# A change to a kernel

A Trainium2 kernel in raw Bass for eight cores. Each change is traced through the code before it is run; then its result is given, and at the end why.

## The inputs

From the reference program:

~~~python
D_MODEL = 1024
BATCH = 1
SEQ = 1024
DEPTH = 2
N_A_LAYERS = DEPTH // 2
N_B_LAYERS = DEPTH - N_A_LAYERS
HG_HEADS = 8
HG_DK = 128
HG_DV = D_MODEL // HG_HEADS
HG_KEY_WIDTH = HG_HEADS * HG_DK
HG_VAL_WIDTH = HG_HEADS * HG_DV
HG_CHUNK = 64
SWA_Q_HEADS = 16
SWA_KV_HEADS = 4
SWA_GROUP = SWA_Q_HEADS // SWA_KV_HEADS
SWA_HEAD_DIM = 64
SWA_WIDTH = SWA_Q_HEADS * SWA_HEAD_DIM
SWA_KV_WIDTH = SWA_KV_HEADS * SWA_HEAD_DIM
WINDOW = 128
SWA_BLOCK = WINDOW
MEM_TOKENS = 256
MEM_HEADS = 4
MEM_HEAD_DIM = 128
MEM_WIDTH = MEM_HEADS * MEM_HEAD_DIM
ROPE_THETA = 10000.0
NORM_EPS = 1e-6
A_IN_SPLITS = (HG_KEY_WIDTH, HG_KEY_WIDTH, HG_VAL_WIDTH, HG_VAL_WIDTH, MEM_WIDTH, MEM_WIDTH)
B_IN_SPLITS = (SWA_WIDTH, SWA_WIDTH, MEM_WIDTH, MEM_WIDTH)
A_IN_WIDTH = sum(A_IN_SPLITS)
B_IN_WIDTH = sum(B_IN_SPLITS)
A_OUT_WIDTH = HG_VAL_WIDTH + MEM_WIDTH
B_OUT_WIDTH = SWA_WIDTH + MEM_WIDTH
kernel_name = "yoco_hgrn2_swa_sink_memory_trunk"
_drawn_inputs = setup_inputs
def setup_inputs(seed: int = 0) -> dict:
    key = jax.random.key(seed)
    ks = jax.random.split(key, 20)
    def nrm(k, shape, scale):
        return jax.random.normal(k, shape, jnp.float32) * scale
    x = nrm(ks[0], (BATCH, SEQ, D_MODEL), 1.0)
    mem = nrm(ks[1], (BATCH, MEM_TOKENS, D_MODEL), 1.0)
    offsets = jax.random.randint(ks[2], (BATCH, 1), 0, 4096, dtype=jnp.int32)
    positions = offsets + jnp.arange(SEQ, dtype=jnp.int32)[None, :]
    return {
        "x": x,
        "mem": mem,
        "positions": positions,
        "pre_norm_g": 1.0 + nrm(ks[3], (DEPTH, D_MODEL), 0.02),
        "post_norm_g": 1.0 + nrm(ks[4], (DEPTH, D_MODEL), 0.02),
        "mem_norm_g": 1.0 + nrm(ks[5], (DEPTH, D_MODEL), 0.02),
        "w_mem_kv": nrm(ks[6], (DEPTH, D_MODEL, 2 * MEM_WIDTH), D_MODEL ** -0.5),
        "a_w_in": nrm(ks[7], (N_A_LAYERS, D_MODEL, A_IN_WIDTH), D_MODEL ** -0.5),
        "a_lb_logits": nrm(ks[8], (N_A_LAYERS + 1, HG_KEY_WIDTH), 0.5),
        "a_out_norm_g": 1.0 + nrm(ks[9], (N_A_LAYERS, HG_VAL_WIDTH), 0.02),
        "a_w_out": nrm(ks[10], (N_A_LAYERS, A_OUT_WIDTH, D_MODEL), A_OUT_WIDTH ** -0.5),
        "kv_norm_g": 1.0 + nrm(ks[11], (D_MODEL,), 0.02),
        "w_kv_shared": nrm(ks[12], (D_MODEL, 2 * SWA_KV_WIDTH), D_MODEL ** -0.5),
        "b_w_in": nrm(ks[13], (N_B_LAYERS, D_MODEL, B_IN_WIDTH), D_MODEL ** -0.5),
        "b_sinks": nrm(ks[14], (N_B_LAYERS, SWA_Q_HEADS), 0.5),
        "b_w_out": nrm(ks[15], (N_B_LAYERS, B_OUT_WIDTH, D_MODEL), B_OUT_WIDTH ** -0.5),
    }
def setup_inputs(seed=0):
    import zlib
    import numpy as np
    out = dict(_drawn_inputs(seed))
    spreads = {}
    factors = {'mem_norm_g': 7.435, 'a_out_norm_g': 10.677, 'kv_norm_g': 17.197, 'b_sinks': 48.527}
    for name, (base, spread) in spreads.items():
        noise = np.random.default_rng([zlib.crc32(name.encode()), seed]).standard_normal(out[name].shape)
        drawn = base * np.exp(spread * noise) if base else spread * noise
        out[name] = __import__('jax').numpy.asarray(drawn.astype(out[name].dtype))
    for name, factor in factors.items():
        out[name] = (out[name] * factor).astype(out[name].dtype)
    return out
~~~

## The kernel

This version passes the check below. Parts that the changes do not touch are left out, as marked.

~~~python
from contextlib import ExitStack
import numpy as np
import concourse.bass as bass
from concourse import mybir
F32 = mybir.dt.float32
F32R = mybir.dt.float32r
I32 = mybir.dt.int32
U8 = mybir.dt.uint8
ACT = mybir.ActivationFunctionType
ALU = mybir.AluOpType
AX = mybir.AxisListType
CORES = 8
P = 128
D = 1024
SEQ = 1024
KB = D // P
# ... lines 17 to 19 left out
HALF = 512
# ... lines 21 to 24 left out
OB = 12
GROUPS = 4
DH = 64
# ... lines 28 to 30 left out
SWA_SCALE = float(DH) ** -0.5
NEG = -1e38
PI = float(np.pi)
SLOTS = 6
MORE_SLOTS = 8
WIDER = 60
WARM = 14
SEGMENTS = ((slice(0, 2), 0, HALF),)
BANKS = 4
CHUNK_UNITS = 4
STAGES = (("f0", 1, 6, 4), ("q", 2, 2, 4), ("v0", 1, 8, 4), ("f1", 1, 8, 4), ("v1", 1, 8, 4), ("mq", 1, 2, 4),
          ("gm", 1, 2, 4), ("mk0", 1, 2, 4), ("mv0", 1, 2, 4), ("g", 2, 2, 4), ("out0", 2, 2, 6), ("mk1", 1, 2, 4),
          ("bq0", 1, 1, 4), ("kv", 1, 2, 4), ("bq1", 1, 1, 4), ("bmq", 1, 1, 4), ("mv1", 1, 2, 4), ("bg", 2, 1, 4), ("bgm", 1, 1, 4),
          ("out1", 2, 1, 6))
SOURCES = {"q": ("a_in", 0), "f0": ("a_in", 2), "f1": ("a_in", 3), "v0": ("a_in", 4), "v1": ("a_in", 5),
           "g": ("a_in", 6), "mq": ("a_in", 8), "gm": ("a_in", 9), "out0": ("a_out", 0), "mk0": ("mem_kv", 0),
           "mv0": ("mem_kv", 1), "mk1": ("mem_kv", 2), "mv1": ("mem_kv", 3), "kv": ("kv", 0), "bq0": ("b_in", 0),
           "bq1": ("b_in", 1),
           "bg": ("b_in", 2), "bmq": ("b_in", 4), "bgm": ("b_in", 5), "out1": ("b_out", 0)}
LATE = (0, 1, 2, 3, 8, 9, 10, 11, 4, 5, 6, 7)
LAST = ((0, 0, 8), (1, 0, 8), (0, 8, 12), (1, 8, 12))
def plan():
    job, unit, units = {}, {}, []
    j = 0
    for name, chunks, blocks, per in STAGES:
        job[name], unit[name] = j, len(units)
        j += chunks * blocks
        src, first = SOURCES[name]
        if name == "out1":
            units += [(src, ch * per + k // 2) for ch, lo, hi in LAST for k in range(lo, hi, 2)]
            continue
        for c in range(chunks):
            units += [(src, (first + c) * per + k // 2) for k in (LATE if name == "out0" else range(2 * per)) if k % 2 == 0]
    return job, unit, units
JOB, UNIT, UNITS = plan()
def slot(u):
# ... lines 67 to 74 stand in the diff
        def sem(name):
            return ctx.enter_context(nc.semaphore(name))
        base = -(-nc.sbuf_base // 64) * 64
        small = [base]
        W0 = 6
        def at(name, kb, shape, dt=F32):
            offset = base + int(kb * 1024)
            assert offset + int(np.prod(shape[1:])) * 4 <= nc.sbuf_usable_end, name
            return nc.alloc_sbuf_tensor_at(name, shape, dt, offset=offset)
# ... lines 84 to 103 left out
        freq = keep("freq", [P, DH // 2])
        pos_i = keep("pos_i", [P, 2], I32)
        pos = keep("pos", [P, 2])
        rope_c = keep("rope_c", [P, 2, DH // 2])
        rope_s = keep("rope_s", [P, 2, DH // 2])
        rope_k = keep("rope_k", [P, 2, DH // 2])
        rope_i = keep("rope_i", [P, 2, DH // 2], I32)
# ... lines 111 to 128 left out
        sinv = keep("sinv", [P, 16])
        starts = [W0 + 8 * i for i in range(SLOTS)] + [W0 + 8 * SLOTS, W0 + 8 * SLOTS + 12]
        w_hi = [at(f"w_hi{i}", a, [P, 2, HALF], F32R) for i, a in enumerate(starts)]
        w_raw = [at(f"w_raw{i}", a + 4, [P, 2, HALF]) for i, a in enumerate(starts)]
        w_lo = [at(f"w_lo{i}", a + 4, [P, 2, HALF], F32R) for i, a in enumerate(starts)]
        XA = W0 + 8 * SLOTS
# ... lines 135 to 148 left out
        A3 = A2 + 32
# ... lines 150 to 153 left out
        QE = at("QE", A3 + 24, [P, 4, HALF])
        level_f = [at("level_f0", A1 + 22.25, [P, LEVELS - 1, P // 2]), at("level_f1", A1 + 17, [P, LEVELS - 1, P // 2])]
        PT = at("PT", A3 + 16, [P, 4, 2, P])
        PT2 = at("PT2", A1 + 12, [P, 4, P])
        ST = at("ST", A1 + 14, [P, 4, P])
        O = at("O", A3 + 24, [P, 2, D])
# ... lines 160 to 163 left out
        OHI = at("OHI", XA, [P, OB, 2 * P], F32R)
        OLO = at("OLO", XA + 12, [P, OB, 2 * P], F32R)
        VM = at("VM", XA + 8, [P, 2, HALF])
        KMT = at("KMT", XA + 20, [P, 2, HALF])
        XT = at("XT", XA + 24, [P, 2, D])
        MHI = at("MHI", A2, [P, KB, MT], F32R)
        MLO = at("MLO", A2 + 8, [P, KB, MT], F32R)
        M = at("M", A2 + 16, [P, 2, D])
        MT0 = at("MT0", A1 + 4, [P, KB, MT])
        PM = at("PM", A2 + 24, [P, 2, MH, MT])
        KT = at("KT", A3, [P, MH, MT])
        MQ = at("MQ", A3 + 4, [P, MH, 2 * P])
        PTM = at("PTM", A3 + 8, [P, 2, MH, 2, P])
        post_row = at("post_row", XA + 32, [P, D])
        YT = at("YT", XA + 36, [P, D])
        HN = at("HN", XA + 40, [P, 2, D])
# ... lines 180 to 183 left out
        KV = at("KV", XA + 40, [P, 2, HALF])
        KR = at("KR", XA + 38, [P, 2, 2 * P])
        RK = at("RK", XA + 36, [P, 2, 2 * P])
        GB = at("GB", A1, [P, D + HALF])
        QR = at("QR", A1 + 6, [P, 2, 4, 2, DH])
        RQ = at("RQ", A1 + 10, [P, 2, HALF])
        QT = at("QT", A1 + 14, [P, 2, 4, P])
        KTZ = at("KTZ", A1 + 18, [P, 2, 2, 2 * P])
        SM = at("SM", A3 + 8, [P, 2, 4, 2, 2 * P])
        PTS = at("PTS", A2, [P, 2, 4, 2, 2, P])
        MQB0 = at("MQB0", XA + 44, [P, HALF])
        GEB = at("GEB", XA + 46, [P, HALF])
        MQB = at("MQB", A3 + 4, [P, MH, P])
# ... lines 197 to 202 stand in the diff
        YB = at("YB", XA + 60, [P, D])
        Z = ctx.enter_context(nc.psum_tensor("Z", [P, BANKS, HALF], F32))
        S = ctx.enter_context(nc.psum_tensor("S", [P, BANKS, HALF], F32))
        s_pre, s_first, s_const = sem("s_pre"), sem("s_first"), sem("s_const")
        s_x_in = [sem(f"s_x_in{k}") for k in range(KB)]
        s_mem_in, s_memt_in, s_xt_in, s_post_in, s_out = sem("s_mem_in"), sem("s_memt_in"), sem("s_xt_in"), sem("s_post_in"), sem("s_out")
        s_w_in = [sem(f"s_w_in{i}") for i in range(MORE_SLOTS)]
        s_w_first, s_w_hi_half, s_w_lo_half = sem("s_w_first"), sem("s_w_hi_half"), sem("s_w_lo_half")
        s_x_first, s_xhi_half, s_xlo_half = sem("s_x_first"), sem("s_xhi_half"), sem("s_xlo_half")
        s_w_hi, s_w_lo, s_w_used = (sem(n) for n in ("s_w_hi", "s_w_lo", "s_w_used"))
        s_job = sem("s_job")
        s_job_read = [sem(f"s_job_read{b}") for b in range(BANKS)]
        s_side = sem("s_side")
        s_side_read = [sem(f"s_side_read{b}") for b in range(BANKS)]
        s_act_step = sem("s_act_step")
        s_dve_step = sem("s_dve_step")
        s_set = sem("s_set")
        s_lb_diff, s_lb_exp, s_lb = sem("s_lb_diff"), sem("s_lb_exp"), sem("s_lb")
        s_rope_arg, s_rope = sem("s_rope_arg"), sem("s_rope")
        s_xhi, s_xlo, s_xsq, s_xacc, s_r, s_rt = (sem(n) for n in ("s_xhi", "s_xlo", "s_xsq", "s_xacc", "s_r", "s_rt"))
        s_qe, s_qclamp, s_qsig, s_q = (sem(n) for n in ("s_qe", "s_qclamp", "s_qsig", "s_q"))
        s_fe, s_fclamp, s_fsig, s_fk, s_flf, s_fcum, s_fdec, s_kd = (
            sem(n) for n in ("s_fe", "s_fclamp", "s_fsig", "s_fk", "s_flf", "s_fcum", "s_fdec", "s_kd"))
        s_dif, s_dec, s_hat, s_qc, s_osq, s_rn = (sem(n) for n in ("s_dif", "s_dec", "s_hat", "s_qc", "s_osq", "s_rn"))
        s_ge, s_gclamp, s_gsig, s_gate, s_minv = (
            sem(n) for n in ("s_ge", "s_gclamp", "s_gsig", "s_gate", "s_minv"))
        s_mr, s_mhi, s_mlo, s_mmax = (sem(n) for n in ("s_mr", "s_mhi", "s_mlo", "s_mmax"))
# ... lines 230 to 235 stand in the diff
        def strided(ap, offset, *dims):
            return bass.AP(tensor=ap.tensor, offset=ap.offset + offset, ap=[list(ap.ap[0])] + [list(d) for d in dims])
        def early(b):
            return T[:, 0, b].rearrange("p s h t -> p (s h t)")
        def late(b):
# ... lines 241 to 243 left out
        class Steps:
            def __init__(self, eng, semaphore):
                self.eng, self.sem, self.n = eng, semaphore, 0
            def add(self, ins):
                ins.then_inc(self.sem, 1)
                self.n += 1
            def wait(self):
                self.eng.wait_ge(self.sem, self.n)
# ... lines 252 to 263 left out
        def bank(j):
            return Z[:, j % BANKS, :]
        def job_full(eng, j):
            eng.wait_ge(s_job, j + 1)
        def job_read(ins, j):
            ins.then_inc(s_job_read[j % BANKS], 1)
        def job_taken(eng, j):
            eng.wait_ge(s_job_read[j % BANKS], j // BANKS + 1)
# ... lines 272 to 275 left out
        def f_full(eng, h, half):
            if h == 2:
                side_full(eng, ("f2", half))
# ... lines 279 to 293 left out
        def side(name):
            return S[:, side_use[name] % BANKS, :]
        def side_full(eng, name):
            eng.wait_ge(s_side, side_use[name] + 1)
        def side_read(ins, name):
            ins.then_inc(s_side_read[side_use[name] % BANKS], 1)
        def side_taken(eng, *names):
            for name in names:
                eng.wait_ge(s_side_read[side_use[name] % BANKS], side_use[name] // BANKS + 1)
# ... lines 303 to 305 left out
        def _(pe):
            mm = nc.tensor.matmul
# ... lines 308 to 314 left out
            def turn(name, blocks, wait):
                wait()
                out = begin(name)
                for i, b in enumerate(blocks):
                    ins = nc.tensor.transpose(out[:, i * P:(i + 1) * P], b, ident[:, :])
                ins.then_inc(s_side, 1)
# ... lines 321 to 378 left out
                def work():
                    turn(("rt", half), [R[:, half * HALF + c:half * HALF + c + P] for c in range(0, HALF, P)],
                         lambda: (pe.wait_ge(s_r, half + 1), pe.wait_ge(s_first, 16 * 2)))
# ... lines 382 to 439 left out
                def work():
                    for part, tbs in enumerate((range(4), range(4, PB))):
                        turn(("kd", h, part), [KP[h % 2][:, tb * P:(tb + 1) * P] for tb in tbs],
                             lambda: pe.wait_ge(s_kd, h + 1))
                return work
            def diagonal(b, w):
                def work():
                    pe.wait_ge(s_fk, 4 * b + 4)
                    pe.wait_ge(s_q, 2 * b + 2)
                    out = begin(("dg", b, w))
                    for i in range(4):
                        ins = mm(out[:, i * P:(i + 1) * P], T[:, w, b, 0, i, :], T[:, 1 - w, b, 1, i, :], start=True, stop=True)
                    ins.then_inc(s_side, 1)
                return work
            def level(b, l):
                def work():
                    e = E2[l % 3]
                    pe.wait_ge(s_hat, LEVELS * b + l + 1)
                    out = begin(("lv", b, l))
                    for i in range(4):
                        ins = mm(out[:, i * P:(i + 1) * P], e[:, 0, i, :], e[:, 1, i, :], start=True, stop=True)
                    ins.then_inc(s_side, 1)
                return work
            def turned_values(b):
                def work():
                    job_taken(pe, JOB[f"v{b}"] + TB - 1)
                    pe.wait_ge(s_flip, 1)
                    out = begin(("vr", b))
                    mm(out, flip[:, :], VW[:, 1, b * HALF:(b + 1) * HALF], start=True, stop=True).then_inc(s_side, 1)
                return work
            def state(b):
                def work():
                    for tb in range(PB):
                        job_taken(pe, JOB[f"v{b}"] + tb)
                    side_taken(pe, *[("kd", 4 * b + i, part) for i in range(4) for part in range(2)])
                    out = begin(("st", b))
                    for i in range(4):
                        for tb in range(PB):
                            ins = mm(out[:, i * P:(i + 1) * P], KDT[:, i, tb, :], VP[:, tb, i * P:(i + 1) * P],
                                     start=(tb == 0), stop=(tb == PB - 1))
                    ins.then_inc(s_side, 1)
                return work
            def mix(b, w):
                def work():
                    for tb in range(PB, TB):
                        job_taken(pe, JOB[f"v{b}"] + tb)
                    side_taken(pe, ("lv", b, LEVELS - 2), ("lv", b, LEVELS - 1), ("st", b))
                    if w:
                        side_taken(pe, ("vr", b))
                    pe.wait_ge(s_qc, b + 1)
                    out = begin(("o", b, w))
                    for i in range(4):
                        h = 4 * b + i
                        o = out[:, i * P:(i + 1) * P]
                        mm(o, PT[:, i, w, :], VW[:, w, h * P:(h + 1) * P], start=True, stop=False)
                        if w == 1:
                            mm(o, PT2[:, i, :], VW[:, 0, h * P:(h + 1) * P], start=False, stop=False)
                        ins = mm(o, T[:, 1, b, 1 - w, i, :], ST[:, i, :], start=False, stop=True)
                    ins.then_inc(s_side, 1)
# ... lines 499 to 514 left out
                def work():
                    turn(("mq", i), [MQT0[:, w, (2 * i + h) * P:(2 * i + h + 1) * P] for h in range(2) for w in range(2)],
                         lambda: (job_taken(pe, JOB["mq"]), job_taken(pe, JOB["mq"] + 1)))
                return work
            def km_turn(layer, i):
                def work():
                    turn(("km", layer, i), [KMT[:, mb, (2 * i + h) * P:(2 * i + h + 1) * P]
                                            for h in range(2) for mb in range(2)],
                         lambda: (job_taken(pe, JOB[f"mk{layer}"]), job_taken(pe, JOB[f"mk{layer}"] + 1)))
                return work
            def mem_scores(w, i):
                def work():
                    side_taken(pe, ("km", w // 2, i), ("mqb",) if w == 2 else ("mq", i))
                    out = begin(("ms", w, i))
                    for a in range(2):
                        h = 2 * i + a
                        q = MQB[:, h, :] if w == 2 else MQ[:, h, w * P:(w + 1) * P]
                        ins = mm(out[:, a * MT:(a + 1) * MT], q, KT[:, h, :], start=True, stop=True)
                    ins.then_inc(s_side, 1)
                return work
            def mem_turn(w, i):
                def work():
                    p = PMB if w == 2 else PM[:, w]
                    turn(("mp", w, i), [p[:, 2 * i + a, k * P:(k + 1) * P] for a in range(2) for k in range(2)],
                         lambda: side_taken(pe, ("ms", w, i)))
                return work
            def mem_mix(w):
                def work():
                    side_taken(pe, ("mp", w, 0), ("mp", w, 1))
                    for mb in range(2):
                        job_taken(pe, JOB[f"mv{w // 2}"] + mb)
                    out = begin(("mo", w))
                    for h in range(MH):
                        for k in range(2):
                            p = PTMB[:, h, k, :] if w == 2 else PTM[:, w, h, k, :]
                            ins = mm(out[:, h * P:(h + 1) * P], p, VM[:, k, h * P:(h + 1) * P], start=(k == 0), stop=(k == 1))
                    ins.then_inc(s_side, 1)
                return work
            def o_turn(i):
                def work():
                    src = [O[:, w, (2 * i + k) * P:(2 * i + k + 1) * P] if i < 4 else
                           OM[:, w, (2 * (i - 4) + k) * P:(2 * (i - 4) + k + 1) * P] for k in range(2) for w in range(2)]
                    turn(("oT", i), src, lambda: side_taken(pe, ("mo", 0), ("mo", 1)) if i >= 4 else pe.wait_ge(s_gate, 2 + 2 * (i // 2)))
                return work
            def pair(name, lhs_hi, lhs_lo, between, ready=None, ch=0, units=4, order=range(KB)):
                jobs([(JOB[name] + 2 * ch + w, win(lhs_hi, w), win(lhs_lo, w)) for w in range(2)], UNIT[name] + units * ch,
# ... lines 561 to 569 left out
            pair("g", *xw, {3: [mem_turn(0, 0)], 4: [mem_turn(0, 1)], 6: [mem_turn(1, 0)], 7: [mem_turn(1, 1)]})
            pair("g", *xw, {1: [mem_mix(0)], 2: [mem_mix(1)], 4: [o_turn(4)], 5: [o_turn(5)], 6: [o_turn(0)], 7: [o_turn(1)]}, ch=1)
            pair("out0", OHI, OLO, {6: [o_turn(2)], 7: [o_turn(3)]}, ready=lambda k: side_taken(pe, ("oT", k // 2)), units=6,
                 order=LATE)
            for w in (1, 0):
                jobs([(out0_job(w, 1), win(OHI, w), win(OLO, w))], UNIT["out0"] + 6, last=(w == 0), order=LATE)
            def h_turn(w, i):
                def work():
                    turn(("h", w, i), [HN[:, w, (4 * i + k) * P:(4 * i + k + 1) * P] for k in range(4)],
                         lambda: pe.wait_ge(s_hn, 2 - w))
# ... lines 580 to 582 left out
            def k_turn():
                turn(("k",), [KR[:, w, a * P:(a + 1) * P] for a in range(2) for w in range(2)], lambda: pe.wait_ge(s_kr, 2))
            def bq_turn(ch):
                def work():
                    turn(("bq", ch), [QR[:, ch, i].rearrange("p o d -> p (o d)") for i in range(4)],
                         lambda: pe.wait_ge(s_qr, ch + 1))
                return work
            def scores(ch, i):
                def work():
                    side_taken(pe, ("k",), ("bq", ch))
                    out = begin(("sc", ch, i))
                    mm(out, QT[:, ch, i, :], KTZ[:, ch].rearrange("p o k -> p (o k)"), start=True, stop=True).then_inc(s_side, 1)
                return work
            def p_turn(ch, i):
                def work():
                    turn(("sp", ch, i), [SM[:, ch, i, o, k * P:(k + 1) * P] for o in range(2) for k in range(2)],
                         lambda: pe.wait_ge(s_sexp, ch + 1))
                return work
            def swa_mix(ch):
# ... lines 602 to 622 stand in the diff
                jobs([(JOB[name] + ch, own(BHI), own(BLO))], UNIT[name] + 4 * ch, between=between, ready=ready)
            s_, p_ = scores, p_turn
            single("bq0", 0, {1: [h_turn(0, 0)], 2: [h_turn(0, 1)]}, ready=lambda k: pe.wait_ge(s_blo, k + 1))
            pair("kv", KHI, KLO, {}, ready=lambda k: side_taken(pe, ("h", 1, k // 4), ("h", 0, k // 4)))
            single("bq1", 0, {1: [bq_turn(0)], 3: [km_turn(1, 0)], 4: [km_turn(1, 1)], 7: [k_turn]})
            single("bmq", 0, {1: [s_(0, 0)], 2: [s_(0, 1)], 4: [s_(0, 2)], 5: [s_(0, 3)], 7: [bq_turn(1)]})
            pair("mv1", MHI, MLO, {0: [mqb_turn], 1: [s_(1, 0)], 2: [s_(1, 1)], 3: [s_(1, 2)], 4: [s_(1, 3)], 5: [p_(0, 0)], 6: [p_(0, 1)],
# ... lines 630 to 636 stand in the diff
            for ch, lo, hi in LAST:
# ... lines 638 to 644 stand in the diff
                    ins = mm(out, OBLO[:, k, :], wh, start=False, stop=(k == OB - 1))
                    if k == OB - 1:
                        ins.then_inc(s_job, 1)
                    elif k % 2:
# ... lines 649 to 660 stand in the diff
                             t["x0"][:, k // 2, :, k % 2, :].rearrange("a p n -> p a n")).then_inc(s_x_in[k], 16)
            src, i = UNITS[0]
            sp.dma_start(x_raw[:, 0, 0:HALF], t["x0"][0, 0, :, 0, :]).then_inc(s_x_first, 16)
            sp.dma_start(w_raw[0][:, 0, :], t[src][i][:, 0, :]).then_inc(s_w_first, 16)
            sp.dma_start(x_raw[:, 0, HALF:], t["x0"][1, 0, :, 0, :]).then_inc(s_x_in[0], 16)
            load_x(1)
            sp.dma_start(w_raw[0][:, 1, :], t[src][i][:, 1, :]).then_inc(s_w_in[0], 16)
# ... lines 668 to 671 left out
            for dst, src in ((lb2[:, :, :], "lb"), (ident[:, :], "ident")):
                sp.dma_start(dst, t[src]).then_inc(s_first, 16)
            load(4)
            load(5)
            sp.wait_ge(s_zero, 1)
            for l in range(LEVELS - 1):
                half = 1 << l
                sp.dma_start(level_f[1][half:P, l, :], t["level"][0:P - half, l, :]).then_inc(s_const, 16)
            for dst, src in ((level_f[0][:, :, :], t["level"]), (window[:, :], t["window"]), (mem_col[:, :, :], t["memg"]),
                             (kv_col[:, :], t["kvg"]), (out_col[:, :], t["outg"]),
                             (sinks[:, :], t["sinks"].to_broadcast([P, 16])),
                             (freq[:, :], t["freq"].to_broadcast([P, DH // 2])), (pos_i[:, :], t["pos"])):
                sp.dma_start(dst, src).then_inc(s_const, 16)
            for u in range(6, len(UNITS)):
                if u == UNIT["g"] + 6:
                    sp.dma_start(XT[:, :, :], t["xt"]).then_inc(s_xt_in, 16)
                if u == UNIT["gm"] + 2:
                    sp.wait_ge(s_job, JOB["v1"] + TB)
                    side_full(sp, ("st", 1))
                    sp.dma_start(MT0[:, :, :], t["memt"]).then_inc(s_memt_in, 16)
                if u == UNIT["mk0"]:
                    sp.dma_start(M[:, :, :], t["mem"]).then_inc(s_mem_in, 16)
                if u == UNIT["out0"] + 6:
                    sp.wait_ge(s_job, JOB["g"] + 4)
                    sp.dma_start(post_row[:, :], t["post"][0:1, :].to_broadcast([P, D])).then_inc(s_post_in, 16)
                if u == UNIT["bg"]:
                    sp.wait_ge(s_job, JOB["kv"] + 2)
                    sp.dma_start(post_row1[:, :], t["post"][1:2, :].to_broadcast([P, D])).then_inc(s_post_in, 16)
                load(u)
            for ch in range(2):
                sp.wait_ge(s_h, 3 + ch)
                sp.dma_start(t["out"][:, ch * HALF:(ch + 1) * HALF], YB[:, ch * HALF:(ch + 1) * HALF]).then_inc(s_out, 16)
            sp.wait_ge(s_out, 32)
        @block.scalar
        def _(act):
            A = nc.scalar.activation
            steps = Steps(act, s_act_step)
# ... lines 709 to 715 stand in the diff
                A(out, out, ACT.Exp, scale=-0.5).then_inc(signal, 1)
            def token_rms(half):
                side_full(act, ("ss", half))
                r = R[:, half * HALF:(half + 1) * HALF]
                side_read(A(r, side(("ss", half)), ACT.Ln, scale=1.0 / D, bias=eps_c[:, :]), ("ss", half))
                side_taken(act, ("ss", half))
                A(r, r, ACT.Exp, scale=-0.5).then_inc(s_r, 1)
            def x_high(k):
                act.wait_ge(s_x_in[k], 16)
                A(XS[:, :, 0, k, :], x_raw[:, k, :].rearrange("p (a n) -> p a n", a=2), ACT.Copy, scale=pre_col[:, 0, k:k + 1])\
# ... lines 726 to 732 left out
            A(XS[:, 0, 0, 0, :], x_raw[:, 0, 0:HALF], ACT.Copy, scale=pre_col[:, 0, 0:1]).then_inc(s_xhi_half, 1)
            act.wait_ge(s_w_first, 16)
            A(w_hi[0][:, 0], w_raw[0][:, 0], ACT.Copy).then_inc(s_w_hi_half, 1)
            act.wait_ge(s_x_in[0], 16)
            A(XS[:, 1, 0, 0, :], x_raw[:, 0, HALF:], ACT.Copy, scale=pre_col[:, 0, 0:1]).then_inc(s_xhi, 1)
            x_high(1)
            act.wait_ge(s_w_in[0], 16)
            A(w_hi[0][:, 1], w_raw[0][:, 1], ACT.Copy).then_inc(s_w_hi, 1)
# ... lines 741 to 753 left out
            def sigmoid_exp(j, out, scale, signal):
                job_full(act, j)
                A(out, bank(j), ACT.Exp, scale=scale).then_inc(signal, 1)
# ... lines 757 to 902 left out
            def m_high(layer):
# ... lines 904 to 906 left out
                for k in range(KB):
                    A(MHI[:, k, :], MT0[:, k, :], ACT.Copy, scale=mem_col[:, layer, k:k + 1]).then_inc(s_mhi, 1)
# ... lines 909 to 916 left out
            def copy_side(dst, name):
                side_full(act, name)
                side_read(A(dst, side(name), ACT.Copy), name)
# ... lines 920 to 938 left out
            def o_high(i):
                side_full(act, ("oT", i))
                s = side(("oT", i)).rearrange("p (k m) -> p k m", k=2)
                for k in range(2):
# ... lines 943 to 947 left out
                    ins.then_inc(s_ohi, 1)
# ... lines 949 to 993 left out
            def y_square(w, ch, j):
# ... lines 995 to 1001 left out
                A(junk, bank(j), ACT.Square, accum_out=yss[:, w, ch:ch + 1]).then_inc(s_yss, 1)
# ... lines 1003 to 1011 left out
            def h_high(w, i):
                side_full(act, ("h", w, i))
                s = side(("h", w, i))
                if w:
                    for k in range(4):
                        kb = 4 * i + k
                        A(BHI[:, kb, :], s[:, k * P:(k + 1) * P], ACT.Copy, scale=pre_col[:, 1, kb:kb + 1])
                for k in range(4):
                    kb = 4 * i + k
                    A(KHI[:, kb, w * P:(w + 1) * P], s[:, k * P:(k + 1) * P], ACT.Copy, scale=kv_col[:, kb:kb + 1]).then_inc(s_khi, 1)
# ... lines 1022 to 1042 left out
            def swa_exp(ch):
# ... lines 1044 to 1049 left out
                c = slice(8 * ch, 8 * ch + 8)
                A(ssnk[:, c], ssnk[:, c], ACT.Exp).then_inc(s_sexp, 1)
            def sp_copy(ch, i):
                copy_side(PTS[:, ch, i].rearrange("p o k t -> p (o k t)"), ("sp", ch, i))
            def gate_b(n):
                if n:
# ... lines 1056 to 1066 stand in the diff
            copy_side(QT[:, 0], ("bq", 0))
            for i in range(2):
                copy_side(KT[:, 2 * i:2 * i + 2, :], ("km", 1, i))
            w_high(79, 81)
            act.wait_ge(s_ktz0, 1)
            side_full(act, ("k",))
            s = side(("k",)).rearrange("p (a t) -> p a t", a=2)
            A(KTZ[0:DH, :, 0, :], s[0:DH], ACT.Copy)
            side_read(A(KTZ[DH:P, :, 1, :], s[DH:P], ACT.Copy), ("k",))
            w_high(81, 84)
            copy_side(QT[:, 1], ("bq", 1))
            copy_job(MQB0[:, :], JOB["bmq"])
            swa_exp(0)
            copy_side(MQB[:, :, :], ("mqb",))
# ... lines 1081 to 1089 left out
            sp_copy(1, 1)
            w_high(90, 91)
            sp_copy(1, 2)
            sp_copy(1, 3)
            gate_b(0)
            w_high(91, 93)
# ... lines 1096 to 1107 stand in the diff
            y_scale(2)
        @block.vector
        def _(dve):
            TT = nc.vector.tensor_tensor
            STT = nc.vector.scalar_tensor_tensor
            TS = nc.vector.tensor_scalar
            COPY = nc.vector.tensor_copy
            steps = Steps(dve, s_dve_step)
            def w_low(first, end):
                for u in range(first, end):
                    dve.wait_ge(s_w_hi, u + 1)
                    TT(w_lo[slot(u)][:, :, :], w_raw[slot(u)][:, :, :], w_hi[slot(u)][:, :, :].bitcast(F32), ALU.subtract)\
                        .then_inc(s_w_lo, 1)
# ... lines 1121 to 1123 left out
            def x_low(k):
                dve.wait_ge(s_xhi, k + 1)
                STT(XS[:, :, 1, k, :], x_raw[:, k, :].rearrange("p (a n) -> p a n", a=2), pre_col[:, 0, k:k + 1],
                    XS[:, :, 0, k, :].bitcast(F32), ALU.mult, ALU.subtract).then_inc(s_xlo, 1)
            def square_sum(into, of, n):
# ... lines 1129 to 1131 left out
                TT(SQ[:, into], SQ[:, into], SQ[:, of], ALU.add).then_inc(s_xacc, 1)
            dve.wait_ge(s_xhi_half, 1)
            STT(XS[:, 0, 1, 0, :], x_raw[:, 0, 0:HALF], pre_col[:, 0, 0:1], XS[:, 0, 0, 0, :].bitcast(F32), ALU.mult, ALU.subtract)\
                .then_inc(s_xlo_half, 1)
            dve.wait_ge(s_w_hi_half, 1)
            TT(w_lo[0][:, 0], w_raw[0][:, 0], w_hi[0][:, 0].bitcast(F32), ALU.subtract).then_inc(s_w_lo_half, 1)
            dve.wait_ge(s_xhi, 1)
            STT(XS[:, 1, 1, 0, :], x_raw[:, 0, HALF:], pre_col[:, 0, 0:1], XS[:, 1, 0, 0, :].bitcast(F32), ALU.mult, ALU.subtract)\
# ... lines 1140 to 1142 left out
            TT(w_lo[0][:, 1], w_raw[0][:, 1], w_hi[0][:, 1].bitcast(F32), ALU.subtract).then_inc(s_w_lo, 1)
# ... lines 1144 to 1156 left out
            TT(SQ[:, 1, 0, :], SQ[:, 1, 0, :], SQ[:, 1, 1, :], ALU.add).then_inc(s_xacc, 1)
            dve.wait_ge(s_first, 16 * 2)
            steps.then(TT(lb[:, :], lb2[:, 0, :], lb2[:, 1, :], ALU.max))
            TT(lb2[:, :, :], lb2[:, :, :], bc(lb[:, :], 2), ALU.subtract).then_inc(s_lb_diff, 1)
# ... lines 1161 to 1164 left out
            TT(oml[:, :], lb[:, :], lbt[:, 1, :], ALU.mult).then_inc(s_lb, 1)
            TT(lb[:, :], lb[:, :], lbt[:, 0, :], ALU.mult).then_inc(s_lb, 1)
# ... lines 1167 to 1179 left out
            def q_gate(j):
                dve.wait_ge(s_qsig, j + 1)
                q = T[:, :, j // 2, 1, j % 2 * 2:j % 2 * 2 + 2, :]
                TT(q, q, QE[:, j, :].rearrange("p (x h t) -> p x h t", x=2, h=2), ALU.mult).then_inc(s_q, 1)
            def clamp(x, src, at_, signal):
                dve.wait_ge(src, at_)
# ... lines 1186 to 1191 left out
            def decay_keys(h):
                dve.wait_ge(s_fdec, h + 1)
                TT(KP[h % 2][:, :], KP[h % 2][:, :], CP[:, 0:PAST], ALU.mult).then_inc(s_kd, 1)
            def f_keys(h):
# ... lines 1196 to 1201 left out
                STT(T[:, 1, h // 4, 0, h % 4, ::-1], FE[h % 2][:, w[1]], oml[:, h:h + 1], FT[h % 2][:, w[1]], ALU.mult, ALU.mult).then_inc(s_fk, 1)
            def f_sums(h):
# ... lines 1204 to 1212 left out
                nc.vector.tensor_tensor_scan(CW[:, 1, h % 4, ::-1], one.to_broadcast([P, P]), FT[h % 2][:, PAST + P:], 0.0,
                                             ALU.mult, ALU.subtract).then_inc(s_fcum, 1)
            def dif(b, l):
# ... lines 1216 to 1220 left out
                if half == P:
                    TT(E2[l % 3][:, 0], CW[:, 0], CW[:, 0, :, P - 1:P].to_broadcast([P, 4, P]), ALU.subtract).then_inc(s_dif, 1)
# ... lines 1223 to 1230 left out
            def carry(b):
                dve.wait_ge(s_dif, LEVELS * (b + 1))
                dve.wait_ge(s_dec, 9 * b + LEVELS)
                TT(CW[:, 1], CW[:, 1], CW[:, 0, :, P - 1:P].to_broadcast([P, 4, P]), ALU.subtract).then_inc(s_carry, 1)
# ... lines 1235 to 1374 left out
            def m_low(layer):
                for k in range(KB):
                    dve.wait_ge(s_mhi, KB * layer + k + 1)
                    STT(MLO[:, k, :], MT0[:, k, :], mem_col[:, layer, k:k + 1], MHI[:, k, :].bitcast(F32), ALU.mult,
                        ALU.subtract).then_inc(s_mlo, 1)
# ... lines 1380 to 1419 left out
            def o_low(n, i):
                s = side(("oT", i)).rearrange("p (k m) -> p k m", k=2)
                dve.wait_ge(s_ohi, 2 * n + 2)
# ... lines 1423 to 1429 left out
            def y_bias(w):
                dve.wait_ge(s_yss, (1, 2, 5)[w])
                TS(yss[:, w, 0:1], yss[:, w, 0:1], 1.0 / D, EPS, ALU.mult, ALU.add).then_inc(s_ybias, 1)
# ... lines 1433 to 1439 left out
            def add_branch(w):
# ... lines 1441 to 1444 left out
                STT(XT[:, w, :], HN[:, w, :], yr[:, w:w + 1], XT[:, w, :], ALU.mult, ALU.add).then_inc(s_h, 1)
# ... lines 1446 to 1448 left out
            def h_low(w, i):
                s = side(("h", w, i))
                dve.wait_ge(s_khi, KB * (1 - w) + 4 * i + 4)
                if w:
                    for k in range(4):
                        kb = 4 * i + k
                        STT(BLO[:, kb, :], s[:, k * P:(k + 1) * P], pre_col[:, 1, kb:kb + 1], BHI[:, kb, :].bitcast(F32),
                            ALU.mult, ALU.subtract).then_inc(s_blo, 1)
# ... lines 1457 to 1514 left out
            def rotary(z, tmp, w):
                n = z.shape[-1] // (DH // 2)
                zz, c, s = (a.rearrange("p (n i) -> p n i", i=DH // 2) for a in (z, tmp[0], tmp[1]))
                TT(c, zz, bc(rope_c[:, w, :], n), ALU.mult)
                ins = TT(s, zz, bc(rope_s[:, w, :], n), ALU.mult)
                return ins, *(a.rearrange("p (n f i) -> p n f i", f=2, i=DH // 2) for a in tmp)
            def k_rotate(w):
                job_taken(dve, JOB["kv"] + w)
                if w:
                    dve.wait_ge(s_kr, 1)
                ins, c, s = rotary(KV[:, w, 0:2 * P], (RK[:, 0, :], RK[:, 1, :]), w)
                steps.then(ins)
                o = KR[:, w, :].rearrange("p (n f i) -> p n f i", f=2, i=DH // 2)
                TT(o[:, :, 0, :], c[:, :, 0, :], s[:, :, 1, :], ALU.subtract)
                TT(o[:, :, 1, :], c[:, :, 1, :], s[:, :, 0, :], ALU.add).then_inc(s_kr, 1)
            def q_rotate(ch):
# ... lines 1531 to 1534 left out
                ins, c, s = rotary(bank(j), (RQ[:, 0, :], RQ[:, 1, :]), 1)
                job_read(ins, j)
                job_taken(dve, j)
                for f, op in ((0, ALU.subtract), (1, ALU.add)):
                    o = QR[:, ch].rearrange("p i o d -> p o i d")[:, :, :, f * (DH // 2):(f + 1) * (DH // 2)]
                    ins = TT(o, c[:, :, f, :].rearrange("p (o i) d -> p o i d", o=2),
                             s[:, :, 1 - f, :].rearrange("p (o i) d -> p o i d", o=2), op)
                ins.then_inc(s_qr, 1)
            def mask(ch, i):
                side_full(dve, ("sc", ch, i))
                side_read(TT(SM[:, ch, i], side(("sc", ch, i)).rearrange("p (o k) -> p o k", o=2), bc(window[:, :], 2), ALU.add),
                          ("sc", ch, i))
            def maxima(ch):
                c = slice(8 * ch, 8 * ch + 8)
                side_taken(dve, ("sc", ch, 3))
                steps.then(nc.vector.tensor_reduce(smax[:, c], SM[:, ch].rearrange("p i o k -> p (i o) k"), AX.X, ALU.max))
                steps.then(STT(smax[:, c], smax[:, c], SWA_SCALE, sinks[:, c], ALU.mult, ALU.max))
                TT(ssnk[:, c], sinks[:, c], smax[:, c], ALU.subtract)
                TS(sneg[:, c], smax[:, c], -1.0, None, ALU.mult).then_inc(s_sneg, 1)
            def denominators(ch):
                c = slice(8 * ch, 8 * ch + 8)
                dve.wait_ge(s_sexp, ch + 1)
                steps.then(TT(sden[:, c], sden[:, c], ssnk[:, c], ALU.add))
                steps.then(nc.vector.reciprocal(sinv[:, c], sden[:, c]))
# ... lines 1559 to 1575 stand in the diff
            q_rotate(0)
            w_low(73, 78)
            k_rotate(0)
            k_rotate(1)
            w_low(78, 80)
            q_rotate(1)
# ... lines 1582 to 1595 left out
            def sp_move(i):
                name = ("sp", 0, i)
                side_full(dve, name)
                side_read(COPY(PTS[:, 0, i].rearrange("p o k t -> p (o k t)"), side(name)), name)
# ... lines 1600 to 1607 left out
            denominators(1)
            w_low(88, 90)
            mem_inverse(2)
            w_low(90, 91)
            clamp(GEB[:, :], s_ge, 7, s_gclamp)
# ... lines 1613 to 1627 stand in the diff
            clamp(GEB[:, :], s_ge, 9, s_gclamp)
            ob_low(1)
            w_low(100, 101)
# ... lines 1631 to 1637 stand in the diff
                c = slice(ch * HALF, (ch + 1) * HALF)
                j = JOB["out1"] + ch
                if ch == 0:
                    y_bias(2)
                dve.wait_ge(s_yss, 5 + ch)
                job_read(TT(YB[:, c], bank(j), post_row1[:, c], ALU.mult), j)
            dve.wait_ge(s_yr, 3)
            for ch in range(2):
                c = slice(ch * HALF, (ch + 1) * HALF)
                job_taken(dve, JOB["out1"] + ch)
                STT(YB[:, c], YB[:, c], yr[:, 2:3], XT[:, 1, c], ALU.mult, ALU.add).then_inc(s_h, 1)
        @block.gpsimd
        def _(pool):
            GT = nc.gpsimd.tensor_tensor
            nc.gpsimd.memset(level_f[1][:, :, :], 0.0).then_inc(s_zero, 1)
            for b in range(2):
# ... lines 1654 to 1665 left out
                side_full(pool, ("dg", b, 1))
# ... lines 1667 to 1669 left out
def constants():
# ... lines 1671 to 1676 left out
    freq = (10000.0 ** (-2.0 * np.arange(DH // 2) / DH)).astype(np.float32).reshape(1, DH // 2)
# ... lines 1678 to 1697 left out
def _own(i, core):
    x, positions = i["x"][0], i["positions"][0]
    at = np.concatenate([128 * (core - 1) - 1 - np.arange(PAST), 128 * (core - 1) + np.arange(2 * P)])
    rows = np.where((at >= 0)[:, None], x[np.maximum(at, 0)], np.zeros((1, 1), x.dtype))
# ... lines 1702 to 1719 left out
~~~

## The check

Each version is built for the chip and then run in the instruction-level simulator with its race detector on. The run must end, and the outputs must be finite and agree with the reference within bounds. A version can fail by a data race, a semaphore race, a deadlock, NaN or inf, wrong values, a read of memory that it has not written, or a refusal by the build. The simulator fills memory that was never written with NaN and refuses most reads of bytes that still belong to an earlier tile.

## Change 1, to the kernel above

~~~diff
--- before.py
+++ after.py
@@ -67,8 +67,10 @@
     return u % SLOTS if u < WIDER else (u - WIDER) % MORE_SLOTS
 def before(u):
     return u - SLOTS if u < WIDER + SLOTS else u - MORE_SLOTS if u >= WIDER + MORE_SLOTS else None
-def loads(u):
-    return u // SLOTS if u < WIDER else (WIDER // SLOTS if slot(u) < SLOTS else 0) + (u - WIDER) // MORE_SLOTS
+def gathered(u):
+    return 0 <= u - UNIT["out1"] < 8
+def landed(u):
+    return 16 * sum(2 if gathered(v) else 1 for v in range(u + 1) if slot(v) == slot(u))
 def build(nc, t):
     ctx = ExitStack()
     with ctx:
@@ -197,6 +199,7 @@
         PMB = at("PMB", A2 + 16, [P, MH, MT])
         PTMB = at("PTMB", A2 + 20, [P, MH, 2, P])
         post_row1 = at("post_row1", XA + 56, [P, D])
+        GBT = at("GBT", A3 + 24, [P, 2, 4, P])
         OBT = at("OBT", A3 + 24, [P, D + HALF])
         OBHI = at("OBHI", XA + 48, [P, OB, P], F32R)
         OBLO = at("OBLO", A1 + 6, [P, OB, P], F32R)
@@ -230,6 +233,7 @@
         s_ohi, s_yss, s_ybias, s_yr, s_h, s_hr, s_hn, s_khi = (
             sem(n) for n in ("s_ohi", "s_yss", "s_ybias", "s_yr", "s_h", "s_hr", "s_hn", "s_khi"))
         s_zero, s_flip, s_carry = sem("s_zero"), sem("s_flip"), sem("s_carry")
+        s_gb, s_oblo = sem("s_gb"), sem("s_oblo")
         s_blo, s_kr, s_ktz0, s_qr, s_sneg, s_sexp = (sem(n) for n in ("s_blo", "s_kr", "s_ktz0", "s_qr", "s_sneg", "s_sexp"))
         def bc(ap, n):
             return ap.unsqueeze(1).to_broadcast([ap.shape[0], n, ap.shape[-1]])
@@ -602,21 +606,21 @@
                 def work():
                     side_taken(pe, *[("sp", ch, i) for i in range(4)])
                     out = begin(("so", ch))
-                    for o in range(2):
-                        for i in range(4):
-                            for k in range(2):
-                                ins = mm(out[:, (4 * o + i) * DH:(4 * o + i + 1) * DH], PTS[:, ch, i, o, k, :],
-                                         KV[:, k, 2 * P + (2 * ch + o) * DH:2 * P + (2 * ch + o + 1) * DH],
-                                         start=(k == 0), stop=(k == 1))
+                    for k in range(2):
+                        for o in range(2):
+                            ins = mm(out[o * DH:(o + 1) * DH, :], KV[:, k, 2 * P + (2 * ch + o) * DH:2 * P + (2 * ch + o + 1) * DH],
+                                     PTS[:, ch, :, o, k, :], start=(k == 0), stop=(k == 1))
                     ins.then_inc(s_side, 1)
                 return work
             def mqb_turn():
                 turn(("mqb",), [MQB0[:, h * P:(h + 1) * P] for h in range(MH)], lambda: job_taken(pe, JOB["bmq"]))
-            def ob_turn(i):
-                def work():
-                    turn(("obT", i), [OBT[:, (4 * i + k) * P:(4 * i + k + 1) * P] for k in range(4)],
-                         lambda: side_taken(pe, ("mo", 2) if i == 2 else ("so", i)))
-                return work
+            def gb_turn(ch):
+                def work():
+                    turn(("gbT", ch), [GB[:, ch * HALF + i * P:ch * HALF + (i + 1) * P] for i in range(4)],
+                         lambda: pe.wait_ge(s_gb, ch + 1))
+                return work
+            def om_turn():
+                turn(("obT", 2), [OBT[:, D + k * P:D + (k + 1) * P] for k in range(4)], lambda: side_taken(pe, ("mo", 2)))
             def own(tensor):
                 return lambda k: tensor[:, k, :]
             def single(name, ch, between, ready=None):
@@ -630,7 +634,7 @@
                                    7: [mem_scores(2, 0)]})
             single("bg", 0, {0: [p_(0, 2)], 1: [p_(0, 3)], 2: [mem_scores(2, 1)], 4: [p_(1, 0)], 5: [p_(1, 1)], 6: [p_(1, 2)], 7: [p_(1, 3)]})
             single("bg", 1, {1: [mem_turn(2, 0)], 2: [swa_mix(0)], 3: [mem_turn(2, 1)], 5: [swa_mix(1)]})
-            single("bgm", 0, {0: [mem_mix(2)], 1: [ob_turn(0)], 6: [ob_turn(1)]})
+            single("bgm", 0, {0: [mem_mix(2)], 1: [gb_turn(0)], 6: [gb_turn(1)]})
             for ch in range(2):
                 job_taken(pe, JOB["out1"] + ch - BANKS)
             u = UNIT["out1"]
@@ -638,7 +642,10 @@
                 out = bank(JOB["out1"] + ch)
                 for k in range(lo, hi):
                     split(pe, u)
-                    side_taken(pe, ("obT", k // 4))
+                    if k < 8:
+                        pe.wait_ge(s_oblo, k // 4 + 1)
+                    else:
+                        side_taken(pe, ("obT", 2))
                     wh, wl = w_hi[slot(u)][:, k % 2, :], w_lo[slot(u)][:, k % 2, :]
                     mm(out, OBHI[:, k, :], wh, start=(k == 0), stop=False)
                     mm(out, OBHI[:, k, :], wl, start=False, stop=False)
@@ -649,12 +656,19 @@
                         release(u, ins)
                     u += k % 2
                     if (ch, k) == (1, 1):
-                        ob_turn(2)()
+                        om_turn()
         @block.sync
         def _(sp):
             def load(u):
                 slot_free(sp, u)
                 src, i = UNITS[u]
+                if gathered(u):
+                    rows = i - i % 2
+                    for o in range(2):
+                        sp.dma_start(w_raw[slot(u)][o * DH:(o + 1) * DH, :, :],
+                                     t[src][rows + o].rearrange("(j d) m n -> d j m n", j=2)[:, :, i % 2, :])\
+                            .then_inc(s_w_in[slot(u)], 16)
+                    return
                 sp.dma_start(w_raw[slot(u)][:, :, :], t[src][i]).then_inc(s_w_in[slot(u)], 16)
             def load_x(k):
                 sp.dma_start(x_raw[:, k, :].rearrange("p (a n) -> p a n", a=2),
@@ -709,7 +723,7 @@
             def w_high(first, end):
                 for u in range(first, end):
                     slot_free(act, u)
-                    act.wait_ge(s_w_in[slot(u)], 16 * (loads(u) + 1))
+                    act.wait_ge(s_w_in[slot(u)], landed(u))
                     A(w_hi[slot(u)][:, :, :], w_raw[slot(u)][:, :, :], ACT.Copy).then_inc(s_w_hi, 1)
             def inverse_rms(out, sums, n, signal):
                 steps.then(A(out, sums, ACT.Ln, scale=1.0 / n, bias=eps_c[:, :]))
@@ -1056,11 +1070,14 @@
                     job_taken(act, JOB["bg"] + n - 1)
                 sigmoid_exp(JOB["bg"] + n if n < 2 else JOB["bgm"], GEB[:, :], -1.0, s_ge)
                 if n == 2:
-                    ob_high(1)
+                    copy_side(GBT[:, 1], ("gbT", 1))
                 sigmoid_end(GEB[:, :], s_gclamp, 7 + n, s_gsig)
-            def ob_high(i):
-                side_full(act, ("obT", i))
-                A(OBHI[:, 4 * i:4 * i + 4, :], side(("obT", i)), ACT.Copy).then_inc(s_ohi, 1)
+            def ob_high(ch):
+                side_taken(act, ("so", ch))
+                A(OBHI[:, 4 * ch:4 * ch + 4, :], GBT[:, ch], ACT.Copy).then_inc(s_ohi, 1)
+            def om_high():
+                side_full(act, ("obT", 2))
+                A(OBHI[:, 8:OB, :], side(("obT", 2)), ACT.Copy).then_inc(s_ohi, 1)
             copy_job(KV[:, 0, :], JOB["kv"])
             copy_job(KV[:, 1, :], JOB["kv"] + 1)
             w_high(78, 79)
@@ -1096,12 +1113,14 @@
             mp_copy(2, 0)
             mp_copy(2, 1)
             w_high(93, 98)
+            copy_side(GBT[:, 0], ("gbT", 0))
             gate_b(1)
             ob_high(0)
             w_high(98, 101)
             gate_b(2)
+            ob_high(1)
             w_high(101, 104)
-            ob_high(2)
+            om_high()
             w_high(104, len(UNITS))
             for ch in range(2):
                 y_square(2, ch, JOB["out1"] + ch)
@@ -1559,17 +1578,20 @@
             def gb_gate(n):
                 j = JOB["bg"] + n if n < 2 else JOB["bgm"]
                 dve.wait_ge(s_gsig, 7 + n)
-                job_read(TT(GB[:, n * HALF:(n + 1) * HALF], bank(j), GEB[:, :], ALU.mult), j)
+                c = slice(n * HALF, (n + 1) * HALF)
+                if n == 2:
+                    job_read(TT(GB[:, c], bank(j), GEB[:, :], ALU.mult), j)
+                    return
+                by_group = [a.rearrange("p (o i d) -> p o i d", o=2, i=4) for a in (bank(j), GEB[:, :])]
+                job_read(TT(GB[:, c].rearrange("p (i o d) -> p o i d", i=4, o=2), *by_group, ALU.mult), j)
+                job_taken(dve, j)
+                g = GB[:, c].rearrange("p (n d) -> p n d", d=DH)
+                TT(g, g, sinv[:, 8 * n:8 * n + 8].unsqueeze(2).to_broadcast([P, 8, DH]), ALU.mult).then_inc(s_gb, 1)
             def swa_gate(ch):
                 side_full(dve, ("so", ch))
-                job_taken(dve, JOB["bg"] + ch)
-                for o in range(2):
-                    for i in range(4):
-                        n = 8 * ch + 2 * i + o
-                        at_ = (4 * o + i) * DH
-                        c = slice(ch * HALF + at_, ch * HALF + at_ + DH)
-                        ins = STT(OBT[:, c], side(("so", ch))[:, at_:at_ + DH], sinv[:, n:n + 1], GB[:, c], ALU.mult, ALU.mult)
-                side_read(ins, ("so", ch))
+                side_taken(dve, ("gbT", ch))
+                g = GBT[:, ch].rearrange("p i q -> p (i q)")
+                side_read(TT(g, side(("so", ch)), g, ALU.mult), ("so", ch))
             nc.vector.memset(KTZ[:, :, :, :], 0.0).then_inc(s_ktz0, 1)
             dve.wait_ge(s_rope, 1)
             w_low(70, 73)
@@ -1613,15 +1635,18 @@
             w_low(91, 92)
             gb_gate(0)
             w_low(92, 93)
+            w_low(93, 97)
             swa_gate(0)
-            w_low(93, 97)
             clamp(GEB[:, :], s_ge, 8, s_gclamp)
             w_low(97, 98)
             gb_gate(1)
-            def ob_low(i):
-                dve.wait_ge(s_ohi, OB + i + 1)
-                side_read(TT(OBLO[:, 4 * i:4 * i + 4, :], side(("obT", i)).rearrange("p (k t) -> p k t", k=4),
-                             OBHI[:, 4 * i:4 * i + 4, :].bitcast(F32), ALU.subtract), ("obT", i))
+            def ob_low(ch):
+                dve.wait_ge(s_ohi, OB + ch + 1)
+                TT(OBLO[:, 4 * ch:4 * ch + 4, :], GBT[:, ch], OBHI[:, 4 * ch:4 * ch + 4, :].bitcast(F32), ALU.subtract).then_inc(s_oblo, 1)
+            def om_low():
+                dve.wait_ge(s_ohi, OB + 3)
+                side_read(TT(OBLO[:, 8:OB, :], side(("obT", 2)).rearrange("p (k t) -> p k t", k=4),
+                             OBHI[:, 8:OB, :].bitcast(F32), ALU.subtract), ("obT", 2))
             ob_low(0)
             swa_gate(1)
             w_low(98, 100)
@@ -1631,7 +1656,7 @@
             gb_gate(2)
             mem_gate(2)
             w_low(101, 104)
-            ob_low(2)
+            om_low()
             w_low(104, len(UNITS))
             dve.wait_ge(s_post_in, 32)
             for ch in range(2):
~~~

### Trace

1. Hunks in order.
 - `loads` gives way to `gathered`/`landed`: wait values on `s_w_in`.
 - New SBUF name `GBT` at A3+24, [P,2,4,P] (4 KiB), over the start of `OBT`.
 - New semaphores `s_gb`, `s_oblo`.
 - `swa_mix` writes its side bank transposed, in two 64-partition halves.
 - `ob_turn` becomes `gb_turn(ch)` and `om_turn`.
 - `bgm` puts gb_turn(0) at k=1 and gb_turn(1) at k=6.
 - out1 waits on `s_oblo` for k<8 and on ("obT",2) otherwise; `om_turn` follows (1,1).
 - `load` issues two DMAs for gathered units; `w_high` waits `landed(u)`.
 - Scalar: `copy_side(GBT[:, ch], ("gbT", ch))`, `ob_high` from GBT, `om_high`.
 - Vector: `gb_gate` permutes and scales, `swa_gate` multiplies into GBT, `ob_low`/`om_low`, and w_low(93,97) moves before swa_gate(0).

2. Unit counts. The stages sum to 60 units before mk1, then mk1 64, bq0 68, kv 72, bq1 76, bmq 80, mv1 84, bg 92, bgm 96, out1 108. So UNIT["out1"]=96 and gathered units are 96..103. For u=0, landed=16. For u=60, slot 0 holds 0,6,...,54 and 60: 11*16=176, the old 16*(10+0+1). For u=96, slot 4 has ten units below 60 plus 64,72,80,88 plus a double one: 256. For u=104, slot 4 again: 272, one more. Both DMAs of a gathered unit must reach their full 16 for that sum, and the slot's next load sits behind `slot_free`. The counts agree.

3. Are gathered rows the right features? out1 unit i=6c+r covers new blocks 2r and 2r+1. Output partition o*64+d of block 4ch+i must be feature 512ch+(4o+i)*64+d. With r=3, m=1: ch=1, head index 3, feature 512+256o+192+d. The DMA reads t[src][6c+2+o], stored m index 1, j=1: block 2*(2+o)+1=5+2o, inside it 64+d, so 640+256o+64+d = 704+256o+d. The needed value is also 704+256o+d. For r=0, m=0: 256o+d on both sides. The gather is right.

4. `swa_mix`. The stationary operand is KV[:,k,64 columns], the moving operand PTS[:,ch,:,o,k,:] is 4*128=512 columns, and the output is partitions 0:64 or 64:128 by 512 fp32, exactly one bank. Order is k0/o0, k0/o1, k1/o0, k1/o1, so two groups are open together in one bank. The Trainium skill's PSUM page says a starting matmul clears bits only in the quadrants it writes, and groups in different quadrants are independent; o=0 has quadrants 0-1 and o=1 has 2-3. The interleaving loses no sum.

5. Head order in the gate. `bank(j)` is viewed as (o i d) and written to GB as (i o d); block i of GB then holds (o d) columns, and its transpose puts o*64+d on partitions and i*128+t on columns, as `swa_mix` does. The scale uses sinv[8n+2i+o], the index `n = 8 * ch + 2 * i + o` used before. The second TT is guarded by `job_taken(dve, j)`, a wait on the first TT's completion. Values match.

6. Side-bank order on the tensor queue near the end. Bank is `side_use[name] % BANKS`, with BANKS=4, and `side_full` waits `side_use[name] + 1` on one running semaphore, so uses are numbered consecutively in issue order. Call mem_turn(2,0) number n.
 - bg ch 1: k=1 ("mp",2,0) is n; k=2 ("so",0) is n+1; k=3 ("mp",2,1) is n+2; k=5 ("so",1) is n+3.
 - bgm: k=0 ("mo",2) is n+4; k=1 ("gbT",0) is n+5; k=6 ("gbT",1) is n+6.
 - out1: ("obT",2) is n+7.
 Each of these functions makes one use. Number n+5 is congruent to n+1 modulo 4: ("gbT",0) has the bank of ("so",0).

7. Who reads ("so",0), and after what? The vector queue in `swa_gate(0)`:
 `side_full(dve, ("so", ch))`
 `side_taken(dve, ("gbT", ch))`
 `side_read(TT(g, side(("so", ch)), g, ALU.mult), ("so", ch))`.
 `side_taken` waits `s_side_read[side_use[name] % BANKS]` for `side_use[name] // BANKS + 1`. Let c be the number of reads that bank had before ("so",0). Then (n+1)//4 = c, and (n+5)//4+1 = c+2. The wait asks for c+2. The c+1st read belongs to ("so",0) and is the increment of the TT that stands behind this very wait. Even if the scalar copy of ("gbT",0) ran, the count would be c+1 only. No other instruction reads ("so",0): the scalar `ob_high(0)` only waits for it to be taken.

8. Could `begin` save this? Its lines are left out. If it waits for the bank's previous use to be read, gb_turn(0) never starts: tensor waits on the vector read, vector waits on the gbT read. If it does not wait, the arithmetic of step 7 still leaves c+1 against c+2. Either way the vector queue stops. The old `swa_gate` waited only for ("so",ch) full and the job read, so ("so",0) could be released before ("obT",0) took its bank.

9. Does the wait concern a different bank for ch=1? ("gbT",1) is n+6, the bank of ("mp",2,1), and ("so",1) is n+3: no such cycle. The fault is confined to ch=0, which is met first.

10. What stops behind it? The vector queue has issued gb_gate(0) and w_low(93,97), then sits in swa_gate(0). `clamp(GEB[:, :], s_ge, 8, ...)` never runs, so scalar gate_b(1) cannot finish, `s_oblo` stays 0, and out1's `pe.wait_ge(s_oblo, k // 4 + 1)` never passes. The move of w_low(93,97) has no part in the cycle.

11. Remaining places. GBT at A3+24 takes 4 KiB, the old `OBT` bytes 0..4095; mem output goes to OBT[:, D:], bytes 4096 and up, so no overlap. GBT is written by `copy_side` before `swa_gate`. `s_ohi` order: ob_high(0), ob_high(1), om_high give OB+1, OB+2, OB+3, matching the waits. `ob_low` reads GBT in SBUF and counts `s_oblo`, whose out1 thresholds are 1 and 2. TT in `swa_gate` has one PSUM input, which is legal. Whether left-out lines still call `loads` cannot be seen.

12. Weighing. The data layout, the gather and the counts hold. The wait in `swa_gate(0)` needs a read that comes after its own, on every schedule, from the numbers n+1 and n+5 with four banks. The forecast is that the run stops with the vector queue waiting on the side-read semaphore of that bank, and the tensor and scalar queues behind it. Nothing found earlier would be reported first.

Verdict before the run: it deadlocks (chance of passing: 4 in 100).

### Result

The version deadlocked.

~~~text
DeadlockException: Deadlock detected!
simulate(): machine quiescent with 47 timeline(s) still parked — deadlock:
  core 0 I-2993: parked on SemWait { wait: SyncWait { sync_type: semaphore, id: 142, ant_name: Some("s_side_read3"), wait_mode: sem_ge_imm, wait_value: Some(25), wait_reg: None }, receive_overhead_ns: 29 }
  core 0 I-3015: parked on De
~~~

## Trying a fix

Step 7 found it. The wait for 25 on `s_side_read3` likely is `swa_gate(0)` waiting for `("gbT", 0)`, side use 99, while `("so", 0)`, use 95, still holds that bank. The rest is cut. Issuing `("gbT", 0)` before `("mo", 2)` gives it another bank; `("gbT", 1)` is clear.

~~~diff
--- before.py
+++ after.py
@@ -635,5 +635,5 @@
             single("bg", 0, {0: [p_(0, 2)], 1: [p_(0, 3)], 2: [mem_scores(2, 1)], 4: [p_(1, 0)], 5: [p_(1, 1)], 6: [p_(1, 2)], 7: [p_(1, 3)]})
             single("bg", 1, {1: [mem_turn(2, 0)], 2: [swa_mix(0)], 3: [mem_turn(2, 1)], 5: [swa_mix(1)]})
-            single("bgm", 0, {0: [mem_mix(2)], 1: [gb_turn(0)], 6: [gb_turn(1)]})
+            single("bgm", 0, {1: [gb_turn(0)], 3: [mem_mix(2)], 6: [gb_turn(1)]})
             for ch in range(2):
                 job_taken(pe, JOB["out1"] + ch - BANKS)
~~~

`("gbT", 0)` becomes n+4 and takes the bank of `("mp", 2, 0)`, which the scalar queue frees first. `("mo", 2)` becomes n+5 and follows the read of `("so", 0)`; before that read the vector queue needs units up to 96, whose slots bg has freed. `("gbT", 1)` stays n+6. The risk is a fault that the deadlock hid, in the gather, the split-partition matmul or the unseen lines. Chance of passing: 82 in 100.

The patched version passed the check.

The pass confirms the new order, which cures the fault; it was not run on a chip. "side use 99" is wrong: the printed names put `("so", 0)` at 99 and `("gbT", 0)` at 103, awaited as 26. The 25 is likely `begin` for `("gbT", 0)`, a left-out body. In exchange `mem_mix(2)` is issued later, and it now reuses the bank that `swa_gate(0)` must read.

## Why change 1 failed

The rule comes from the code: a consumer may wait for a later side use only if that use comes fewer than four uses after the one whose read it still owes. Four uses later is the same bank, and its count includes the owed read. Later still is no better on another bank if `begin` waits for its bank to be read, as the 25 suggests: the tensor queue stops at the use four later and never issues those behind it. Before the change `swa_gate(0)` waited for nothing that the tensor queue issued after `("so", 0)`. A chip would hang too: the wait can never be met, which the Trainium skill's hang page lists as a cause (not run).

The trace in hindsight. The forecast was right. Step 7 decided it, with the bank numbers of step 6. The printed side uses give c = 24, so the vector queue asks for 26, and 25 is c+1, the read of ("so", 0) itself; that fits the first branch of step 8, where the tensor queue also stops. Step 8 left the body of `begin` open; the verdict did not need it. Step 11 rests on left-out lines for the memory output in `OBT` and for any remaining call of `loads`; the patched version's pass settles the latter for the build. No second fault showed in the patched version.

To carry over. When a consumer gains a wait on a later use of a rotating bank, number the uses in issue order and check that the later use comes less than one full round of banks after the use whose read the consumer itself still owes.
